# A change to a kernel

A Trainium2 kernel in raw Bass. Each change is traced through the code before it is run; then its result is given, and at the end why.

## The inputs

From the reference program:

~~~python
D_MODEL = 1024
BATCH = 1
SEQ = 256
DEPTH = 2
POOL_GROUPS = 4
POOL_GROUP_DIM = 64
POOL_WINDOWS = (2, 4, 8, 16)
D_POOL = POOL_GROUPS * POOL_GROUP_DIM
D_CONV = 256
CONV_WIDTH = 31
N_HEADS = 8
N_KV_HEADS = 2
HEAD_DIM = 64
D_ATTN = N_HEADS * HEAD_DIM
D_KV = N_KV_HEADS * HEAD_DIM
IDX_HEADS = 8
IDX_DIM = 64
TOPK_MAX = 256
Q_BLOCK = 128
ROPE_THETA = 10000.0
N_BRANCH = 3
IN_SIZES = (D_POOL, 2 * D_CONV, D_ATTN, D_KV, D_KV, IDX_HEADS * IDX_DIM, IDX_DIM, IDX_HEADS, N_BRANCH * D_MODEL)
D_IN = sum(IN_SIZES)
D_FF = 2816
FFN_CONV_WIDTH = 3
LN_EPS = 1e-5
DEEPNORM_ALPHA = (2 * DEPTH) ** 0.25
DEEPNORM_BETA = (8 * DEPTH) ** -0.25
DEPTH_2 = 4
GRID_W = 64
CTX_LEN = 256
N_MIXERS = 3
MIX_WIDTH = D_MODEL
A_HEADS = 16
A_KV_HEADS = 4
A_GROUP = A_HEADS // A_KV_HEADS
A_IN = A_HEADS * HEAD_DIM + 2 * A_KV_HEADS * HEAD_DIM + MIX_WIDTH
B_HEADS = MIX_WIDTH // HEAD_DIM
WIN_H = 8
WIN_W = 16
B_IN = 3 * B_HEADS * HEAD_DIM + MIX_WIDTH
C_V_DIM = 2 * HEAD_DIM
def setup_inputs(seed=0):
    out = dict(first_inputs(seed))
    for name, value in second_inputs(seed + 1).items():
        if name != "x":
            out[name + "_2"] = value
    return out
def setup_inputs(seed=0):
    import zlib
    import numpy as np
    out = dict(_drawn_inputs(seed))
    spreads = {}
    factors = {'b_in': 5.788,
     'conv_dw_b': 7.286,
     'conv_ln_g': 8.0,
     'conv_ln_b': 8.0,
     'ffn_dw_b': 6.487,
     'norm_g_2': 8.0,
     'ada_b_2': 7.906,
     'a_q_g_2': 8.0,
     'a_k_g_2': 8.0,
     'b_q_g_2': 8.0,
     'b_k_g_2': 8.0,
     'b_rpb_2': 8.0,
     'c_q_g_2': 8.0,
     'c_k_g_2': 8.0,
     'c_lam_q1_2': 64.0,
     'c_lam_k1_2': 64.0,
     'c_lam_q2_2': 7.067,
     'c_lam_k2_2': 8.0,
     'c_subln_g_2': 8.0}
    for name, (base, spread) in spreads.items():
        noise = np.random.default_rng([zlib.crc32(name.encode()), seed]).standard_normal(out[name].shape)
        drawn = base * np.exp(spread * noise) if base else spread * noise
        out[name] = __import__('jax').numpy.asarray(drawn.astype(out[name].dtype))
    for name, factor in factors.items():
        out[name] = (out[name] * factor).astype(out[name].dtype)
    return out
~~~

## The kernel

This version passes the check below. Parts that the changes do not touch are left out, as marked.

~~~python
from contextlib import ExitStack
import math
import concourse.bass as bass
import numpy as np
from concourse import mybir
P = 128
D = 1024
KC = D // P
T = 256
C = 256
N2 = T + C
DEPTH = 2
DEPTH2 = 4
HD = 64
# ... lines 15 to 17 left out
D_FF = 2816
FC = D_FF // P
NG = 3 * KC
TOPK = 64
ALPHA = (2 * DEPTH) ** 0.25
LN_EPS = 1e-5
# ... lines 24 to 27 left out
GRID_W = 64
# ... lines 29 to 32 left out
FILL = [2, 2, 2, 2, 2]
# ... lines 34 to 48 left out
def const_layout():
    at, out = 0, {}
    def put(name, w):
        nonlocal at
        out[name] = (at, w)
        at += w
# ... lines 55 to 71 left out
CL, NC_COLS = const_layout()
N_TILES = DEPTH * (5 + 1 + 4 + 2 + 5 + NG + KC + KC + 2 * FC + FC) + DEPTH2 * 24 + sum(
    2 * n_kv_chunks(k) + 3 * KC for k in KINDS)
def tile_plan():
    plan, at = "", {}
    def put(name, l, kinds):
# ... lines 78 to 93 stand in the diff
        put("v", L, "R" * nk)
        put("k", L, "P" * nk)
        put("qz", L, "PP" * KC)
        put("last", L, "RRRR" * FILL_SLOT[L])
        put("w_out", L, "P" * KC)
    assert len(plan) == N_TILES
    return plan, at
PLAN, AT = tile_plan()
SPLIT_NO = np.cumsum([k != "R" for k in PLAN]) - 1
def build_program(nc, wall, consts, pos, x_in, ctx_in, nbias, y_out):
    F = mybir.dt.float32
# ... lines 105 to 109 left out
    with ExitStack() as stack:
# ... lines 111 to 125 left out
        x2 = sb("x2", [P, KC, N2])
# ... lines 127 to 131 left out
        g_hi = split_buffer("g_hi", [KC, T], 0)
        g_lo = split_buffer("g_lo", [KC, T], 2048)
# ... lines 134 to 147 left out
        d1 = sb("d1", [P, KC, T])
        sq = sb("sq", [P, 4, N2])
        sq8 = sq[:, :, :].rearrange("p a (b t) -> p (a b) t", b=2)
        rstd = sb("rstd", [P, N2])
        sc_c = sb("sc_c", [P, 2 * KC])
        th_c = sb("th_c", [P, 2 * KC])
        ada = sb("ada", [P, DEPTH2, 24, 2])
        mod = sb("mod", [P, KC, 2])
        raw = sb("raw", [P, 2, N2])
        shf = sb("shf", [P, 2, N2])
        rot = sb("rot", [P, 2, N2])
        pt = sb("pt", [P, 2, N2])
        pr = sb("pr", [P, 3, N2])
# ... lines 161 to 169 left out
        qT = d1[:, 4:8, :].rearrange("p (s a) t -> p s (a t)", s=2)
        W1 = TAPS - 1 + T
        cpad = r1f[:, 0:2 * W1].rearrange("p (j t) -> p j t", j=2)
# ... lines 173 to 179 stand in the diff
        relu = raw[:, :, 0:384]
        e1 = shf[:, :, 0:384]
        yev = pt
        mev = rot
        fst = d1[:, 0:6, :]
        posi, ki32 = d1[:, 5, :].bitcast(I32), d1[:, 6, :].bitcast(I32)
# ... lines 186 to 200 left out
        sbk = [psum(f"score{i}") for i in range(2)]
        tb = psum("tbank")
        ob = psum("obank")
        st = psum("stat")
        def cc(name, i=0, n=1):
            o, _ = CL[name]
            return cst[:, o + i:o + i + n]
        def cw(name):
            o, w = CL[name]
            return cst[:, o:o + w]
# ... lines 211 to 217 stand in the diff
            s_ready s_relu relu_used score_ready s_max exp_done t_ready t_read o_ready o_read oT_ready
            y_evac y_gated merged_ready mix_evac mix_used ff_evac ff_conv ff_tanh ff_ready
            k_sq ss_ready rk_ready q_sq qss_ready qss_read rq_ready z_evac zs_ready gated_ready comb_ready
            oss_ready ors_ready osb_ready nb_used v_ready k_used lam_sum lam_exp gs_ready yo_evac yo_used st_read""".split()
        S = {n: sem(n) for n in names}
# ... lines 223 to 234 left out
        def units(kind, need_ctx):
            tiles = (0, 1, 2) if need_ctx else (0, 1)
# ... lines 237 to 249 left out
        def rbase(L):
            return 10 * DEPTH + kbase(L) + KC * L
# ... lines 252 to 254 left out
            return KC * len(units(KINDS[L], L < DEPTH2 - 1))
        def ebase(L):
# ... lines 257 to 263 stand in the diff
            if s < 16 * DEPTH:
                l, i = s // 16, s % 16
# ... lines 266 to 269 left out
            else:
                eng.wait_ge(S["exp_done"], s - 16 * DEPTH + 8 * DEPTH + 1)
        @block.sync
        def _(sp):
# ... lines 274 to 278 left out
            sp.dma_start(x2[:, :, T:N2], ctx_in).then_inc(S["ctx_in"], 16)
# ... lines 280 to 287 left out
            for m in range(0, KC, 2):
                sp.wait_ge(S["x2_ready"], (DEPTH2 - 1) * KC + m + 2)
                sp.dma_start(y_out[:, m:m + 2, :], x2[:, m:m + 2, 0:T]).then_inc(S["out_done"], 16)
            sp.wait_ge(S["out_done"], 16 * KC // 2)
        @block.tensor
        def _(pe):
            n = dict(tile=0, g=0, s=0, t=0, o=0, h=0, ada=0)
            c_vec = sc_c[:, :].rearrange("p (k v) -> p k v", v=2)
            def tile(after=0):
                t = n["tile"] + after
# ... lines 298 to 303 stand in the diff
            def tile_done(ins):
                t = n["tile"]
                ins.then_inc(slot_used[t % RING] if PLAN[t] == "R" else S["split_done"], 1)
                n["tile"] += 1
# ... lines 308 to 311 left out
            def bank():
                g = n["g"]
                if g >= 3:
# ... lines 315 to 329 stand in the diff
                    pass
            def h_wait(k):
                pe.wait_ge(S["h_ready"], (n["h"] - 1) * KC + k + 1)
            def ada_row():
                out = bank()
                for j in range(4):
                    w = tile()
                    for k in range(KC):
                        ins = pe.matmul(out[0:2, j * P:(j + 1) * P], c_vec[:, k, :], w[:, k, :],
                                        start=(k == 0), stop=(k == KC - 1))
                        if k < KC - 1:
                            yield
                    tile_done(ins)
                    yield
            def ada_columns():
                r = n["ada"]
                n["ada"] += 1
# ... lines 347 to 362 stand in the diff
                        pe.wait_ge(S["consts_in"], 16)
                    if i:
                        pe.wait_ge(S["r_ready"], (i - 1) * KC + m + 1)
                    ins = pe.matmul(st[:, 0:T], cw("ones_d"), r1[:, m, :], start=(m == 0), stop=(m == KC - 1))
# ... lines 367 to 384 stand in the diff
                for t in range(2):
                    for k in range(KC):
                        ins = pe.matmul(out[:, t * P:(t + 1) * P], x2[:, k, t * P:(t + 1) * P], w[:, k, :],
# ... lines 388 to 464 left out
                for m in range(KC):
# ... lines 466 to 474 left out
                    out = bank()
# ... lines 476 to 479 left out
                    tile_done(ins)
# ... lines 481 to 490 stand in the diff
                        slot = m * FC + k
                        if m == 0:
                            pe.wait_ge(S["ff_ready"], l * FC + k + 1)
                        if slot % KC == 0:
                            w = tile()
# ... lines 496 to 502 stand in the diff
            def transpose_bank(src, blocks):
                if n["t"]:
                    pe.wait_ge(S["t_read"], n["t"])
                for j in range(blocks):
                    ins = pe.transpose(tb[:, j * P:(j + 1) * P], src(j), ident)
                ins.then_inc(S["t_ready"], 1)
                n["t"] += 1
            def block2(L):
# ... lines 511 to 513 left out
                for m in range(KC):
                    pe.wait_ge(S["x2_sq"], L * KC + m + 1)
                    ins = pe.matmul(st[:, :], cw("ones_d"), sq[:, m % 4, :], start=(m == 0), stop=(m == KC - 1))
                    ins.then_inc(S["sq_summed"], 1)
# ... lines 518 to 521 left out
                def ones_head(j):
# ... lines 523 to 525 left out
                    pe.matmul(st[:, :], cw("ones_head"), sq[:, j % 2, :], start=True, stop=True).then_inc(S["ss_ready"], 1)
                pe.wait_ge(S["h_full"], (6 + L) * KC)
# ... lines 528 to 538 left out
                for j in range(nk):
                    run(chunk(h(N2), N2, h_wait if j == 0 else None))
# ... lines 541 to 654 left out
                for m in range(2):
                    if m == 0:
                        pe.wait_ge(S["gated_split"], (L + 1) * KC)
# ... lines 658 to 666 stand in the diff
        @block.scalar
        def _(act):
            n = dict(tile=0, g=0, step=0, ada=0, row=0, hi=0)
            def seq(ins):
# ... lines 671 to 679 stand in the diff
                        act.wait_ge(slot_used[t % RING], t // RING + 1)
                    else:
                        act.wait_ge(S["split_done"], int(SPLIT_NO[t]) + 1)
                n["g"] += 1
                return gb[(n["g"] - 1) % 3]
            def hi_parts(last):
                while n["hi"] <= min(last, N_TILES - 1):
                    t = n["hi"]
                    n["hi"] += 1
                    if PLAN[t] != "R":
                        q = int(SPLIT_NO[t])
                        act.wait_ge(wslot[t % RING], 16 * (t // RING + 1))
                        if q >= SPLITS:
                            act.wait_ge(S["split_done"], q - SPLITS + 1)
# ... lines 694 to 700 stand in the diff
            def ada_columns_out():
                r = n["ada"]
                n["ada"] += 1
                act.wait_ge(S["ada_col"], r + 1)
                b = op(0)
# ... lines 706 to 737 stand in the diff
                    act.activation(raw[:, R % 2, 0:T], b[:, 0:T], ACT.Identity, bias=cc(name, j)).then_inc(S["raw_ready"], 1)
                    act.wait_ge(S["raw_ready"], R + 1)
                    act.sem_inc(S["bank_read"], 1)
# ... lines 741 to 746 stand in the diff
                act.sem_inc(S["vw_evac"], 1)
                for j in range(2):
                    b = op()
                    seq(act.activation(zt[:, j, 0:T], b[:, 0:T], ACT.Identity, bias=half[:, l, 2 * j:2 * j + 1], scale=0.5))
                    act.sem_inc(S["bank_read"], 1)
                    b = op()
                    seq(act.activation(zt[:, j, T:2 * T], b[:, 0:T], ACT.Tanh, bias=half[:, l, 2 * j + 1:2 * j + 2], scale=0.5))
                    act.sem_inc(S["bank_read"], 1)
                    act.sem_inc(S["conv_ab"], 1)
                for j in range(2):
                    b = op()
                    seq(act.activation(upool[:, j, 16:16 + T], b[:, 0:T], ACT.Identity, bias=cc(f"b_pool{l}", j)))
                    act.sem_inc(S["bank_read"], 1)
                act.sem_inc(S["pool_in"], 1)
# ... lines 761 to 763 left out
                for i in range(NG):
                    if i < 8:
# ... lines 766 to 770 left out
                        act.activation(relu[:, i % 2, :], sbk[i % 2][:, 0:384], ACT.Relu).then_inc(S["s_relu"], 1)
# ... lines 772 to 780 left out
                    act.activation(gates[:, i, :], b[:, 0:T], ACT.Tanh, bias=half[:, l, 4 + i:5 + i], scale=0.5)\
                        .then_inc(S["bank_read"], 1)
# ... lines 783 to 792 left out
                    if i == 10:
# ... lines 794 to 796 left out
                        act.activation(zh[:, 0, 0:T], rstd[:, 0:T], ACT.Square).then_inc(S["crstd"], 1)
# ... lines 798 to 803 left out
                for m in range(KC):
# ... lines 805 to 808 left out
                    act.activation(yev[:, m % 2, :], b[:, :], ACT.Copy, scale=0.5).then_inc(S["bank_read"], 1)
                    n["g"] += 1
                    b = gb[(n["g"] - 1) % 3]
                    seq(act.activation(mev[:, m % 2, 0:T], b[:, 0:T], ACT.Copy, scale=0.5))
                    act.sem_inc(S["bank_read"], 1)
                    act.sem_inc(S["y_evac"], 1)
                for m in range(KC):
# ... lines 816 to 837 stand in the diff
                    act.wait_ge(S["ff_ready"], J - 1)
                act.activation(sbk[J % 2][:, 0:T], fst[:, 2 * (J % 3), :], ACT.Tanh, scale=0.5).then_inc(S["ff_tanh"], 1)
            def residual_chunk(l, which, m, tiles):
                M = (2 * l + which) * KC + m
                b = op(tiles)
                if M >= 2:
                    act.wait_ge(S["r_ready"], M - 1)
                seq(act.activation(pt[:, m % 2, 0:T], b[:, 0:T], ACT.Copy))
                act.sem_inc(S["bank_read"], 1)
                act.sem_inc(S["mix_evac"], 1)
            def block2(L):
# ... lines 849 to 854 left out
                for m in range(KC):
                    if L == 0:
                        act.wait_ge(S["h_full"], 4 * KC + m + 1)
                        act.wait_ge(S["ctx_in"], 16)
                    else:
                        act.wait_ge(S["x2_ready"], (L - 1) * KC + m + 1)
                    if m >= 4:
                        act.wait_ge(S["sq_summed"], L * KC + m - 3)
                    act.activation(sq[:, m % 4, :], x2[:, m, :], ACT.Square).then_inc(S["x2_sq"], 1)
                act.wait_ge(S["sq_summed"], (L + 1) * KC)
                seq(act.activation(lnv, st[:, :], ACT.Ln, bias=EPC[:, 1:2]))
                seq(act.activation(rstd[:, :], lnv, ACT.Exp, scale=-0.5))
                act.activation(zh[:, 0, :], rstd[:, :], ACT.Square).then_inc(S["rstd_ready"], 1)
                for m in range(KC):
                    act.wait_ge(S["normed"], (5 + L) * KC + m + 1)
                    act.activation(h2[:, m, 0:T], h2[:, m, 0:T], ACT.Identity, bias=ada[:, L, m, 0:1], scale=mod[:, m, 0:1])\
                        .then_inc(S["h_full"], 1)
                for _ in range(FILL_RMS[L]):
                    ada_row_out()
                act.wait_ge(S["h_full"], (6 + L) * KC)
                for m in range(KC):
                    act.wait_ge(S["h_ctx"], L * KC + m + 1)
                    act.activation(h_hi[:, m, :], h2[:, m, :], ACT.Copy).then_inc(S["h_hi_ready"], 1)
                def evac_qk(R, dst_sq, gain, signal, N):
# ... lines 879 to 882 left out
                    act.activation(raw[:, R % 2, 0:N], b[:, 0:N], ACT.Identity, scale=gain).then_inc(S["raw_ready"], 1)
                    act.wait_ge(S["raw_ready"], R + 1)
                    act.sem_inc(S["bank_read"], 1)
                    act.sem_inc(signal, 1)
                def rk(j):
# ... lines 888 to 893 left out
                    act.activation(zh[:, j % 2, :], zt[:, j % 2, :], ACT.Square).then_inc(S["rk_ready"], 1)
                for j in range(nk):
                    b = op()
                    seq(act.activation(vv[:, :, j * P:(j + 1) * P], b[:, :].rearrange("p (t n) -> p t n", t=4), ACT.Copy))
                    act.sem_inc(S["bank_read"], 1)
                    act.sem_inc(S["v_ready"], 1)
# ... lines 900 to 908 left out
                def evac_z(c):
# ... lines 910 to 915 left out
                    act.sem_inc(S["bank_read"], 1)
                    act.sem_inc(S["z_evac"], 1)
# ... lines 918 to 950 left out
                for m in range(KC):
                    b = op()
                    M = L * KC + m
                    if M >= 2:
                        act.wait_ge(S["x2_ready"], M - 1)
                    if need_ctx:
                        act.activation(rot[:, m % 2, T:N2], b[:, T:N2], ACT.Copy, scale=ada[:, L, 16 + m, 1:2])
                    seq(act.activation(rot[:, m % 2, 0:T], b[:, 0:T], ACT.Copy, scale=ada[:, L, 16 + m, 0:1]))
                    act.sem_inc(S["bank_read"], 1)
                    act.sem_inc(S["yo_evac"], 1)
            act.wait_ge(S["rope_args"], 1)
            act.activation(cos1, d1[:, 0, :], ACT.Sin)
            act.activation(sin1, d1[:, 1, :], ACT.Sin).then_inc(S["rope_tab"], 1)
# ... lines 964 to 972 stand in the diff
        def _(dve):
            n = dict(step=0, t=0, o=0, h=0, lo=0)
            def split_to(last):
                lo_parts(dve, "D", last, n)
            def seq(ins):
                n["step"] += 1
                ins.then_inc(S["dve_step"], 1)
                dve.wait_ge(S["dve_step"], n["step"])
            def refine(y, y2, mean_sq, scale, eps, read=None):
                x = zs[:, 0, 0:y.shape[1]]
                ins = dve.tensor_scalar(x, mean_sq, scale, eps, ALU.mult, ALU.add)
                seq(ins)
                if read:
                    dve.sem_inc(S[read], 1)
                seq(dve.scalar_tensor_tensor(y2, y2, -0.5, x, ALU.mult, ALU.mult))
                seq(dve.scalar_tensor_tensor(y, y2, 1.5, y, ALU.add, ALU.mult))
            def layer_norm(i, g_name, b_name=None):
                dve.wait_ge(S["mean_ready"], i + 1)
# ... lines 991 to 1010 stand in the diff
                    dve.wait_ge(S["sin_mul"], turned(R) - 1)
                dve.stream_shuffle(shf[:, R % 2, 0:N], raw[:, R % 2, 0:N], [(i + 16) % 32 for i in range(32)]).then_inc(S["shuffled"], 1)
                seq(dve.tensor_tensor(dst, raw[:, R % 2, 0:N], cos, ALU.mult))
                dve.sem_inc(S["raw_used"], 1)
            def rope_end(R, N, dst, scale=None):
# ... lines 1016 to 1024 left out
            def block1(l):
                seq(dve.memset(cpad[:, :, 0:TAPS - 1], 0.0))
                dve.memset(upool[:, :, 0:16], 0.0).then_inc(S["pads"], 1)
                first = AT["heads", l]
# ... lines 1029 to 1044 left out
                for i in range(NG):
# ... lines 1046 to 1073 left out
                    if i == 9:
# ... lines 1075 to 1077 left out
                        dve.tensor_tensor(cacc[:, 1, :], cacc[:, 1, :], st[:, 0:T], ALU.subtract).then_inc(S["conv_centred"], 1)
# ... lines 1079 to 1097 left out
                    if 0 <= u - 1 < 8:
# ... lines 1099 to 1103 left out
                        dve.tensor_copy(pt[:, v % 2, 0:384], tb[:, 0:384]).then_inc(S["t_read"], 1)
# ... lines 1105 to 1124 left out
                for half_ in range(2):
                    dve.wait_ge(S["t_ready"], n["t"] + 1)
                    seq(dve.tensor_copy(oT1[:, 2 * half_:2 * half_ + 2, :], tb[:, :].rearrange("p (c t) -> p c t", c=2)))
                    dve.sem_inc(S["t_read"], 1)
                    n["t"] += 1
                dve.sem_inc(S["oT_ready"], 1)
# ... lines 1131 to 1144 left out
                for j in range(FC):
                    J = l * FC + j
                    for v in range(2):
# ... lines 1148 to 1154 left out
                        dve.sem_inc(S["bank_read"], 1)
                        if v == 0:
                            dve.sem_inc(S["ff_conv"], 1)
# ... lines 1158 to 1163 left out
            def ff_gate(l, J, j):
# ... lines 1165 to 1171 left out
                dve.tensor_tensor(ff_lo[:, j, :], ff, ff_hi[:, j, :].bitcast(F), ALU.subtract).then_inc(S["ff_ready"], 1)
            def residual(l, which, m):
                M = (2 * l + which) * KC + m
                split_to((AT["down", l] + (m * FC + FC - 1) // KC if which else AT["w_o", l] + m) + AHEAD)
                dve.wait_ge(S["h_full"], (2 * l + which + 1) * KC)
                dve.wait_ge(S["mix_evac"], M + 1)
                dve.scalar_tensor_tensor(r1[:, m, :], x2[:, m, 0:T], ALPHA, pt[:, m % 2, 0:T], ALU.mult, ALU.add).then_inc(S["r_ready"], 1)
            def block2(L):
# ... lines 1180 to 1184 left out
                bias = cst[:, CL["ada_b"][0] + 24 * L:CL["ada_b"][0] + 24 * L + 24]
                dve.wait_ge(S["ada_evac"], 6 * L + 4)
# ... lines 1187 to 1191 left out
                dve.wait_ge(S["rstd_ready"], 5 + L + 1)
                refine(rstd[:, :], zh[:, 0, :], st[:, :], 1.0, EPS)
                for m in range(KC):
                    dve.tensor_tensor(h2[:, m, :], x2[:, m, :], rstd[:, :], ALU.mult).then_inc(S["normed"], 1)
                for m in range(KC):
                    dve.wait_ge(S["h_hi_ready"], n["h"] * KC + m + 1)
                    dve.tensor_tensor(h_lo[:, m, :], h2[:, m, :], h_hi[:, m, :].bitcast(F), ALU.subtract).then_inc(S["h_ready"], 1)
# ... lines 1199 to 1212 left out
                for j in range(nk):
                    R = rbase(L) + j
# ... lines 1215 to 1235 left out
                def biggest(c, u):
# ... lines 1237 to 1245 left out
                    if kind == "B" and t < 2:
# ... lines 1247 to 1252 left out
                        if t == 1:
                            dve.sem_inc(S["nb_used"], 1)
# ... lines 1255 to 1280 left out
                def group(c, u):
# ... lines 1282 to 1291 left out
                    dve.tensor_copy(pt[:, g % 2, :], tb[:, :]).then_inc(S["t_read"], 1)
                    n["t"] += 1
                def output(c, u):
# ... lines 1295 to 1313 left out
                    if u == NU - 1:
                        if kind == "C":
                            output_squares(c)
                        else:
                            dve.sem_inc(S["osb_ready"], 1)
# ... lines 1319 to 1336 left out
                def gate_out(c):
# ... lines 1338 to 1341 left out
                    dve.sem_inc(S["t_read"], 1)
                    dve.sem_inc(S["gated_ready"], 1)
                def place(c):
                    return (c + nk) % KC
                def split_gated(c):
                    x = gated[:, place(c), 0:NQ]
                    seq(dve.tensor_copy(h_hi[:, c, 0:NQ], x))
                    dve.tensor_tensor(h_lo[:, c, 0:NQ], x, h_hi[:, c, 0:NQ].bitcast(F), ALU.subtract).then_inc(S["gated_split"], 1)
# ... lines 1350 to 1389 left out
                for m in range(KC):
                    dve.wait_ge(S["yo_evac"], L * KC + m + 1)
                    dve.tensor_tensor(x2[:, m, 0:NQ], x2[:, m, 0:NQ], rot[:, m % 2, 0:NQ], ALU.add).then_inc(S["x2_ready"], 1)
# ... lines 1393 to 1416 left out
            dve.sem_inc(S["rope_args"], 1)
# ... lines 1418 to 1423 left out
            dve.sem_inc(S["lam_sum"], 1)
            seq(dve.tensor_scalar(GS, cc("subln"), 0.5 * (1 - LAMBDA_INIT), None, ALU.mult))
            dve.wait_ge(S["lam_exp"], 1)
            seq(dve.tensor_tensor(LAM[:, 4:5], LAM[:, 3:4], LAM[:, 2:3], ALU.subtract))
# ... lines 1428 to 1430 left out
            dve.tensor_scalar(sc_c[:, :], sc_c[:, :], 0.5, None, ALU.mult).then_inc(S["c_ready"], 1)
            dve.wait_ge(S["rope_tab"], 1)
# ... lines 1433 to 1438 stand in the diff
            for L in range(DEPTH2):
                block2(L)
        @block.gpsimd
        def _(pool):
            n = dict(step=0, lo=0)
            def seq(ins):
                n["step"] += 1
                ins.then_inc(S["pool_step"], 1)
                pool.wait_ge(S["pool_step"], n["step"])
            def sin_mul(R, N, sin):
                pool.wait_ge(S["shuffled"], turned(R) + 1)
                if R >= 2:
                    pool.wait_ge(S["roped"], R - 1)
# ... lines 1452 to 1461 stand in the diff
                u = upool
                a, b = ptmp[:, 0, :], ptmp[:, 1, :]
# ... lines 1464 to 1485 left out
                        yield
                seq(pool.tensor_tensor(pmix[:, 0, :], pmix[:, 0, :], u[:, 0, 16:E], ALU.subtract))
# ... lines 1488 to 1494 stand in the diff
                seq(pool.tensor_tensor(v1, pt[:, 0, 0:272], cw(f"vwi_b{l}"), ALU.add))
                pool.tensor_scalar(wi, v1[:, 2 * P:2 * P + 16], (HD * 8) ** -0.5, None, ALU.mult).then_inc(S["v1_ready"], 1)
                sums = window_sums(l)
                for j in range(5, 10):
                    split_to(AT["heads", l] + 12 + j - 5 + AHEAD)
# ... lines 1500 to 1508 left out
                for m in range(KC):
# ... lines 1510 to 1512 left out
                    seq(pool.tensor_tensor(x, x, zh[:, m % 2, 0:T], ALU.add))
# ... lines 1514 to 1520 stand in the diff
                nk = n_kv_chunks(kind)
# ... lines 1522 to 1528 left out
                if kind == "B":
                    pool.wait_ge(S["h_full"], 6 * KC)
                    for head in range(4):
                        load_bias(head)
                for m in range(KC):
                    pool.wait_ge(S["normed"], (5 + L) * KC + m + 1)
                    pool.tensor_scalar(h2[:, m, T:N2], h2[:, m, T:N2], mod[:, m, 1:2], ada[:, L, m, 1:2], ALU.mult, ALU.add).then_inc(S["h_ctx"], 1)
# ... lines 1536 to 1549 left out
                def z_side(c):
# ... lines 1551 to 1555 left out
                    pool.tensor_tensor(zs[:, c % 2, 0:NQ], zs[:, c % 2, 0:NQ], zh[:, c % 2, 0:NQ], ALU.add).then_inc(S["zs_ready"], 1)
# ... lines 1557 to 1591 left out
def pack_weights(a):
    tiles = []
    ada = [a["ada_w_2"][L][:, m * P:(m + 1) * P] for L in range(DEPTH2) for m in range(24)]
# ... lines 1595 to 1601 stand in the diff
        w = a["w_in"][l]
# ... lines 1603 to 1608 stand in the diff
                tiles.append(w_tile(w[:, OFF_CONV + o + j * P:OFF_CONV + o + (j + 1) * P]))
        for j in range(2):
            tiles.append(w_tile(w[:, OFF_POOL + j * P:OFF_POOL + (j + 1) * P]))
        tiles.append(w_tile(w[:, OFF_K + two]))
        for c in range(4):
            tiles.append(w_tile(w[:, OFF_Q + q1[c]]))
        for i in range(NG):
            tiles.append(w_tile(w[:, OFF_G + i * P:OFF_G + (i + 1) * P]))
        rows = np.concatenate(head_cols(PAIRS1))
        for m in range(KC):
            s = slice(m * P, (m + 1) * P)
# ... lines 1620 to 1634 stand in the diff
        w = a[f"{kind.lower()}_w_in_2"][seen[kind]]
# ... lines 1636 to 1647 left out
        rows = np.concatenate(cols)
# ... lines 1649 to 1663 left out
def pack_consts(a):
    out = np.zeros((P, NC_COLS), np.float32)
    def put(name, v):
        o, w = CL[name]
        v = np.asarray(v)
        out[:, o:o + w] = v.reshape(v.shape[0], -1) if v.ndim > 1 else np.broadcast_to(v.reshape(P, 1) if v.size == P and w == 1 else v, (P, w))
    put("ident", np.eye(P)); put("ones_d", np.full((P, P), 1 / D)); put("ones_c", np.full((P, P), 1 / 256))
    heads = np.kron(np.eye(2), np.ones((HD, HD)))
# ... lines 1672 to 1723 left out
def pack_neighbour_bias(rpb):
    t = np.arange(T)
    row, col = t // GRID_W, t % GRID_W
# ... lines 1727 to 1753 left out
~~~

## The check

Each version is built for the chip and then run in the instruction-level simulator with its race detector on. The run must end, and the outputs must be finite and agree with the reference within bounds. A version can fail by a data race, a semaphore race, a deadlock, NaN or inf, wrong values, a read of memory that it has not written, or a refusal by the build. The simulator fills memory that was never written with NaN and refuses most reads of bytes that still belong to an earlier tile. The race detector takes semaphore waits and drains, with what follows from them, as order. Queue order serves between TensorE's matmuls and transposes, except in the row-tile case below; on another engine it does not order a compute instruction's write after an earlier compute instruction's read, whatever the distance. It also counts as data races, when nothing orders them, two engines on one PSUM bank and 32-partition quadrant, reads included; two matmuls from different row tiles of one tiling mode into one bank and quadrant; and two Pool instructions in which different Q7 cores both read or both write the same 16 partitions, the cores being counted from each operand's start partition. A wait on an engine's compute instruction covers its earlier compute instructions. Most reads of SBUF or PSUM bytes last written under another tensor's name are refused, padding included.

## Change 1, to the kernel above

~~~diff
--- before.py
+++ after.py
@@ -78,16 +78,19 @@
         nonlocal plan
         at[name, l] = len(plan)
         plan += kinds
-    put("ln", 0, "RRRR" * FILL[0])
+    def after_norm(i, name, l, kinds):
+        nonlocal plan
+        plan += kinds[:2] + "RRRR" * FILL[i]
+        at[name, l] = len(plan) - 2
+        plan += kinds[2:]
     for l in range(DEPTH):
-        put("heads", l, "DDDDD" + "R" + "D" * 11)
+        after_norm(2 * l, "heads", l, "DDDDD" + "R" + "D" * 11)
         put("gates", l, "P" * NG)
         put("out", l, "R" * KC)
         put("w_o", l, "D" * KC)
-        put("ln", 1 + 2 * l, "RRRR" * FILL[1 + 2 * l])
-        put("up", l, "PP" * FC)
+        after_norm(1 + 2 * l, "up", l, "PP" * FC)
         put("down", l, "D" * FC)
-        put("ln", 2 + 2 * l, "RRRR" * FILL[2 + 2 * l])
+    put("ln", 2 * DEPTH, "RRRR" * FILL[2 * DEPTH])
     for L, kind in enumerate(KINDS):
         nk = n_kv_chunks(kind)
         put("rms", L, "RRRR" * FILL_RMS[L])
@@ -173,7 +176,6 @@
         cacc = r1f[:, 576:576 + 2 * T].rearrange("p (j t) -> p j t", j=2)
         upool = r1f[:, 1100:1100 + 2 * (16 + T)].rearrange("p (j t) -> p j t", j=2)
         ypool, yconv, oT1 = d1[:, 0:2, :], d1[:, 2:4, :], d1[:, 4:8, :]
-        ada_rows = shf
         pmix = zs[:, :, 0:T]
         ptmp = zh[:, :, 0:272]
         score = eb[:, 0, 0:384]; amask = eb[:, 1, 0:384]
@@ -211,7 +213,7 @@
         ident = cw("ident")
         names = """ss_used pads consts_in pos_in x_in ctx_in bias_in0 bias_in1 bias_in2 bias_in3 out_done
             hi_ready split_done h_hi_ready h_full h_ctx ada_gate gated_split bank_read act_step dve_step pool_step dve_setup pool_setup rope_args rope_tab c_tanh c_ready half_ready
-            mean_ready centred squared var_ready sq_summed rstd_ready normed h_ready r_ready x2_ready x2_sq ada_evac ada_row ada_col
+            mean_ready centred squared var_ready var_read sq_summed rstd_ready normed h_ready r_ready x2_ready x2_sq ada_evac ada_row ada_col
             raw_ready shuffled sin_mul roped raw_used vw_evac v1_ready
             conv_ab conv_in conv_done cmean conv_centred csq cvar crstd conv_n conv_t yconv_ready
             pool_in pool_mixed pool_mm ypool_ready
@@ -257,7 +259,12 @@
             return 8 * DEPTH + sum(n_units(i) for i in range(L))
         def up_bank(l, i):
             before = 2 * FILL[0] + l * (17 + NG + 2 * KC + KC + 2 * FILL[1] + 2 * FC + KC + 2 * FILL[2])
-            return (before + 17 + NG + 2 * KC + KC + 2 * FILL[1 + 2 * l] + i) % 3
+            rows = FILL[1 + 2 * l] * (1 if i < 3 else 2)
+            return (before + 17 + NG + 2 * KC + KC + rows + i) % 3
+        def ada_rows(r):
+            return (pr[:, 1:3, :] if r < sum(FILL) else shf)[0:2, r % 2, :]
+        def nrm(m):
+            return (sbk[0], sbk[1], tb, st)[m % 4][:, (m // 4) * T:(m // 4) * T + T]
         def wait_scores_read(eng, s):
             if s < 0:
                 return
@@ -298,6 +305,8 @@
                 if PLAN[t] == "R":
                     pe.wait_ge(wslot[t % RING], 16 * (t // RING + 1))
                     return ring[:, t % RING, :, :]
+                return split_tile(t)
+            def split_tile(t):
                 pe.wait_ge(slot_used[t % RING], t // RING + 1)
                 q = int(SPLIT_NO[t]) % SPLITS
                 return w_hi[:, q, :, :], w_lo[:, q, :, :]
@@ -315,15 +324,18 @@
                     pe.wait_ge(S["bank_read"], g - 2)
                 n["g"] += 1
                 return gb[g % 3]
-            def chunk(rhs, N, wait=None):
-                w, out = tile(), bank()
+            def chunk(rhs, N, wait=None, at=None):
+                w, out = tile() if at is None else split_tile(at), bank()
                 for k in range(KC):
                     if wait:
                         wait(k)
                     ins = product(out[:, 0:N], w, k, rhs(k), k == 0, k == KC - 1)
                     if k < KC - 1:
                         yield
-                tile_done(ins)
+                if at is None:
+                    tile_done(ins)
+                else:
+                    ins.then_inc(S["split_done"], 1)
                 yield
             def run(gen):
                 for _ in gen:
@@ -347,16 +359,17 @@
                 out = bank()
                 pe.wait_ge(S["ada_row"], r + 1)
                 for j in range(4):
-                    ins = pe.transpose(out[:, 2 * j:2 * j + 2], ada_rows[0:2, r % 2, j * P:(j + 1) * P], ident[0:2, 0:2])
+                    ins = pe.transpose(out[:, 2 * j:2 * j + 2], ada_rows(r)[:, j * P:(j + 1) * P], ident[0:2, 0:2])
                 ins.then_inc(S["ada_col"], 1)
-            def fill(rows):
-                for r in range(rows):
-                    run(ada_row())
-                    if r:
-                        ada_columns()
-                if rows:
-                    ada_columns()
-            def layer_norm(i):
+            def layer_norm(i, first=None):
+                h = lambda k: (g_hi[:, k, :], g_lo[:, k, :])
+                at = n["tile"]
+                if first:
+                    n["tile"] += 2
+                ada = (_ for r in range(FILL[i]) for _ in ada_row())
+                def ada_part(steps):
+                    for _ in range(steps):
+                        next(ada, None)
                 for m in range(KC):
                     if i == 0 and m == 0:
                         pe.wait_ge(S["x_in"], 16)
@@ -367,18 +380,31 @@
                 ins.then_inc(S["mean_ready"], 1)
                 if i == 0:
                     pe.wait_ge(S["c_ready"], 1)
-                fill(1)
+                ada_part(KC)
                 for m in range(KC):
                     pe.wait_ge(S["squared"], i * KC + m + 1)
                     ins = pe.matmul(ob[:, 0:T], cw("ones_d"), sq8[:, m, :], start=(m == 0), stop=(m == KC - 1))
-                ins.then_inc(S["var_ready"], 1)
-                fill(FILL[i] - 1)
-                if i < 2 * DEPTH:
-                    n["h"] += 1
+                    if m == KC - 1:
+                        ins.then_inc(S["var_ready"], 1)
+                    ada_part(1)
+                if not first:
+                    run(ada)
+                    for _ in range(FILL[i]):
+                        ada_columns()
+                    return
+                n["h"] += 1
+                ada_part(3 * KC)
+                for _ in chunk(h, T, h_wait, at):
+                    ada_part(3)
+                run(ada)
+                run(chunk(h, T, None, at + 1))
+                run(chunk(h, T))
+                for _ in range(FILL[i]):
+                    ada_columns()
             def block1(l):
                 h = lambda k: (g_hi[:, k, :], g_lo[:, k, :])
-                run(chunk(h, T, h_wait))
-                for _ in range(4):
+                layer_norm(2 * l, True)
+                for _ in range(2):
                     run(chunk(h, T))
                 w, out = tile(), bank()
                 pe.wait_ge(S["h_full"], (2 * l + 1) * KC)
@@ -481,10 +507,10 @@
                 for m in range(KC):
                     run(chunk(lambda k: (m_hi[:, k, :], m_lo[:, k, :]), T,
                               (lambda k: pe.wait_ge(S["merged_ready"], l * KC + k + 1)) if m == 0 else None))
-                layer_norm(1 + 2 * l)
-                for j in range(2 * FC):
+                layer_norm(1 + 2 * l, True)
+                for j in range(3, 2 * FC):
                     assert n["g"] % 3 == up_bank(l, j)
-                    run(chunk(h, T, h_wait if j == 0 else None))
+                    run(chunk(h, T))
                 for m in range(KC):
                     out = bank()
                     for k in range(FC):
@@ -496,7 +522,6 @@
                         ins = product(out[:, 0:T], w, slot % KC, (ff_hi[:, k, :], ff_lo[:, k, :]), k == 0, k == FC - 1)
                         if slot % KC == KC - 1:
                             tile_done(ins)
-                layer_norm(2 + 2 * l)
             def index_or_exp_free(s):
                 if s >= 2:
                     wait_scores_read(pe, s - 2)
@@ -658,9 +683,9 @@
                     tile_done(product(out[m][:, 0:NQ], w[m], k, (h_hi[:, k, 0:NQ], h_lo[:, k, 0:NQ]), False, True))
                 for m in range(2, KC):
                     run(chunk(h(NQ), NQ))
-            layer_norm(0)
             for l in range(DEPTH):
                 block1(l)
+            layer_norm(2 * DEPTH)
             for L in range(DEPTH2):
                 block2(L)
             assert n["tile"] == N_TILES
@@ -671,9 +696,11 @@
                 n["step"] += 1
                 ins.then_inc(S["act_step"], 1)
                 act.wait_ge(S["act_step"], n["step"])
-            def op(tiles=1):
+            def op(tiles=1, at=None):
                 n["tile"] += tiles
-                if tiles:
+                if at is not None:
+                    act.wait_ge(S["split_done"], int(SPLIT_NO[at]) + 1)
+                elif tiles:
                     hi_parts(n["tile"] - 1 + AHEAD)
                     t = n["tile"] - 1
                     if PLAN[t] == "R":
@@ -694,7 +721,7 @@
                         act.activation(w_hi[:, q % SPLITS, :, :], ring[:, t % RING, :, :], ACT.Copy).then_inc(S["hi_ready"], 1)
             def ada_row_out():
                 b = op(4)
-                seq(act.activation(ada_rows[0:2, n["row"] % 2, :], b[0:2, :], ACT.Copy))
+                seq(act.activation(ada_rows(n["row"]), b[0:2, :], ACT.Copy))
                 act.sem_inc(S["bank_read"], 1)
                 act.sem_inc(S["ada_row"], 1)
                 n["row"] += 1
@@ -706,32 +733,42 @@
                 seq(act.activation(ada[:, :, :, :].rearrange("p l m v -> p (l m v)")[:, r * 8:(r + 1) * 8], b[:, 0:8], ACT.Copy))
                 act.sem_inc(S["bank_read"], 1)
                 act.sem_inc(S["ada_evac"], 1)
-            def fill(rows):
-                for r in range(rows):
-                    ada_row_out()
-                    if r:
-                        ada_columns_out()
-                if rows:
+            def ada_columns_all(rows):
+                act.wait_ge(S["bank_read"], n["g"])
+                for _ in range(rows):
                     ada_columns_out()
-            def layer_norm(i, b_name):
+            def layer_norm(i, b_name, first=True):
+                act.preload_act_table_set("natural_log_exp_and_others")
+                if first:
+                    n["tile"] += 2
+                    hi_parts(n["tile"] - 1)
                 for m in range(KC):
                     act.wait_ge(S["centred"], i * KC + m + 1)
                     act.activation(sq8[:, m, :], d1[:, m, :], ACT.Square).then_inc(S["squared"], 1)
-                fill(1)
                 act.wait_ge(S["var_ready"], i + 1)
                 seq(act.activation(lnv[:, 0:T], ob[:, 0:T], ACT.Ln, bias=EPC[:, 0:1]))
+                act.sem_inc(S["var_read"], 1)
                 seq(act.activation(rstd[:, 0:T], lnv[:, 0:T], ACT.Exp, scale=-0.5))
                 act.activation(zh[:, 0, 0:T], rstd[:, 0:T], ACT.Square).then_inc(S["rstd_ready"], 1)
-                fill(FILL[i] - 1)
                 for m in range(KC):
                     act.wait_ge(S["normed"], i * KC + m + 1)
-                    if i < 2 * DEPTH:
-                        act.activation(g_hi[:, m, :], d1[:, m, :], ACT.Identity, bias=cc(b_name, m)).then_inc(S["h_hi_ready"], 1)
+                    if first:
+                        act.activation(g_hi[:, m, :], nrm(m), ACT.Identity, bias=cc(b_name, m)).then_inc(S["h_hi_ready"], 1)
                     else:
-                        act.activation(x2[:, m, 0:T], d1[:, m, :], ACT.Identity, bias=cc(b_name, m)).then_inc(S["h_full"], 1)
+                        act.activation(x2[:, m, 0:T], nrm(m), ACT.Identity, bias=cc(b_name, m)).then_inc(S["h_full"], 1)
+                for _ in range(FILL[i]):
+                    ada_row_out()
+                if first:
+                    act.wait_ge(S["h_ready"], (i + 1) * KC)
+                    for m in range(KC):
+                        act.activation(x2[:, m, 0:T], nrm(m), ACT.Identity, bias=cc(b_name, m)).then_inc(S["h_full"], 1)
+                else:
+                    ada_columns_all(FILL[i])
             def block1(l):
+                layer_norm(2 * l, f"ln2_b{l - 1}" if l else "ln_in_b")
+                early = n["tile"] - 2 - 4 * FILL[2 * l]
                 def plain(name, j, k):
-                    b = op()
+                    b = op(0, early + k) if k < 2 else op()
                     R = 10 * l + k
                     if R >= 2:
                         act.wait_ge(S["raw_used"], R - 1)
@@ -741,6 +778,8 @@
                 plain(f"b_ki{l}", 0, 0)
                 for j in range(4):
                     plain(f"b_qi{l}", j, 1 + j)
+                    if j == 1:
+                        ada_columns_all(FILL[2 * l])
                 b = op()
                 seq(act.activation(pt[:, 0, 0:272], b[:, 0:272], ACT.Copy))
                 act.sem_inc(S["bank_read"], 1)
@@ -816,22 +855,24 @@
                     residual_chunk(l, 0, m, 1)
                 layer_norm(1 + 2 * l, f"ln1_b{l}")
                 act.wait_ge(S["h_full"], (2 * l + 2) * KC)
+                early = n["tile"] - 2 - 4 * FILL[1 + 2 * l]
                 for j in range(FC):
                     J = l * FC + j
                     for v in range(2):
-                        b = op()
+                        b = op(0, early + v) if j == 0 else op()
                         e = 2 * (J % 3) + v
                         if J >= 3:
                             act.wait_ge(S["ff_ready"], J - 2)
                         act.activation(fst[:, e, :], b[:, 0:T], ACT.Identity, bias=cc(f"ffn_b{l}", v * FC + j),
                                        scale=cc(f"ffn_w{l}", 3 * (v * FC + j) + 2)).then_inc(S["ff_evac"], 1)
+                        if j == 1 and v == 0:
+                            ada_columns_all(FILL[1 + 2 * l])
                     if j:
                         ff_tanh(J - 1)
                 ff_tanh(l * FC + FC - 1)
                 base = n["tile"]
                 for m in range(KC):
                     residual_chunk(l, 1, m, (m * FC + FC - 1) // KC + 1 - (n["tile"] - base))
-                layer_norm(2 + 2 * l, f"ln2_b{l}")
             def ff_tanh(J):
                 act.wait_ge(S["ff_conv"], J + 1)
                 if J >= 2:
@@ -964,9 +1005,9 @@
             act.wait_ge(S["lam_sum"], 1)
             act.activation(LAM[:, 2:4], LAM[:, 0:2], ACT.Exp).then_inc(S["lam_exp"], 1)
             act.activation(th_c[:, :], cw("c"), ACT.Tanh, scale=0.5).then_inc(S["c_tanh"], 1)
-            layer_norm(0, "ln_in_b")
             for l in range(DEPTH):
                 block1(l)
+            layer_norm(2 * DEPTH, f"ln2_b{DEPTH - 1}", False)
             for L in range(DEPTH2):
                 block2(L)
         @block.vector
@@ -991,20 +1032,23 @@
                 for m in range(KC):
                     dve.tensor_tensor(d1[:, m, :], r1[:, m, :], st[:, 0:T], ALU.subtract).then_inc(S["centred"], 1)
                 dve.wait_ge(S["centred"], (i + 1) * KC)
-                dve.wait_ge(S["squared"], (i + 1) * KC)
+                dve.wait_ge(S["var_read"], i + 1)
+                x, rs = st[:, 0:T], ob[:, T:2 * T]
+                seq(dve.tensor_scalar(x, ob[:, 0:T], LN_EPS, None, ALU.add))
                 dve.wait_ge(S["rstd_ready"], i + 1)
-                refine(rstd[:, 0:T], zh[:, 0, 0:T], ob[:, 0:T], 1.0, LN_EPS)
-                for m in range(KC):
-                    dve.scalar_tensor_tensor(d1[:, m, :], d1[:, m, :], cc(g_name, m), rstd[:, 0:T], ALU.mult, ALU.mult)\
-                        .then_inc(S["normed"], 1)
-                if b_name is None:
-                    return
-                split_to(AT["ln", i] + 4 * FILL[i] + 1)
-                for m in range(KC):
+                seq(dve.scalar_tensor_tensor(x, zh[:, 0, 0:T], -0.5, x, ALU.mult, ALU.mult))
+                seq(dve.scalar_tensor_tensor(rs, x, 1.5, rstd[:, 0:T], ALU.add, ALU.mult))
+                def low(m):
                     dve.wait_ge(S["h_hi_ready"], n["h"] * KC + m + 1)
-                    dve.scalar_tensor_tensor(g_lo[:, m, :], d1[:, m, :], cc(b_name, m), g_hi[:, m, :].bitcast(F), ALU.add, ALU.subtract)\
+                    dve.scalar_tensor_tensor(g_lo[:, m, :], nrm(m), cc(b_name, m), g_hi[:, m, :].bitcast(F), ALU.add, ALU.subtract)\
                         .then_inc(S["h_ready"], 1)
-                n["h"] += 1
+                for m in range(KC):
+                    dve.scalar_tensor_tensor(nrm(m), d1[:, m, :], cc(g_name, m), rs, ALU.mult, ALU.mult).then_inc(S["normed"], 1)
+                    if b_name and m:
+                        low(m - 1)
+                if b_name:
+                    low(KC - 1)
+                    n["h"] += 1
             def rope_start(R, N, cos, dst):
                 dve.wait_ge(S["raw_ready"], R + 1)
                 if turned(R) >= 2:
@@ -1433,6 +1477,7 @@
             dve.wait_ge(S["x_in"], 16)
             seq(dve.tensor_scalar(sin1, sin1, cc("rope_sign"), None, ALU.mult))
             dve.sem_inc(S["dve_setup"], 1)
+            split_to(1)
             layer_norm(0, "ln_in_g", "ln_in_b")
             for l in range(DEPTH):
                 block1(l)
@@ -1452,10 +1497,6 @@
                 pool.tensor_tensor(rot[:, R % 2, 0:N], shf[:, R % 2, 0:N], sin, ALU.mult).then_inc(S["sin_mul"], 1)
             def split_to(last):
                 lo_parts(pool, "P", last, n)
-            def stream(i, b_name):
-                for m in range(KC):
-                    pool.wait_ge(S["normed"], i * KC + m + 1)
-                    pool.tensor_scalar(x2[:, m, 0:T], d1[:, m, :], cc(b_name, m), None, ALU.add).then_inc(S["h_full"], 1)
             def window_sums(l):
                 pool.wait_ge(S["pool_in"], l + 1)
                 pool.wait_ge(S["pads"], l + 1)
@@ -1488,7 +1529,6 @@
                 yield
                 pool.tensor_tensor(pmix[:, 1, :], pmix[:, 1, :], u[:, 1, 16:E], ALU.subtract).then_inc(S["pool_mixed"], 1)
             def block1(l):
-                stream(2 * l, f"ln2_b{l - 1}" if l else "ln_in_b")
                 for j in range(5):
                     sin_mul(10 * l + j, T, sin1)
                 pool.wait_ge(S["vw_evac"], l + 1)
@@ -1514,7 +1554,6 @@
                     seq(pool.tensor_tensor(x, x, zh[:, m % 2, T:2 * T], ALU.add))
                     seq(pool.tensor_copy(m_hi[:, m, :], x))
                     pool.tensor_tensor(m_lo[:, m, :], x, m_hi[:, m, :].bitcast(F), ALU.subtract).then_inc(S["merged_ready"], 1)
-                stream(2 * l + 1, f"ln1_b{l}")
                 split_to(AT["down", l])
             def block2(L):
                 kind, need_ctx = KINDS[L], L < DEPTH2 - 1
@@ -1595,7 +1634,6 @@
     def fill(n):
         for _ in range(n):
             tiles.append(w_tile(ada.pop(0)))
-    fill(4 * FILL[0])
     q1 = head_cols(PAIRS1, ROPE_ORDER)
     two = np.concatenate([ROPE_ORDER, HD + ROPE_ORDER])
     for l in range(DEPTH):
@@ -1603,6 +1641,8 @@
         tiles.append(w_tile(w[:, OFF_KI + np.concatenate([ROPE_ORDER, ROPE_ORDER])]))
         for c in range(4):
             tiles.append(w_tile(w[:, OFF_QI + c * P + two]))
+            if c == 0:
+                fill(4 * FILL[2 * l])
         tiles.append(w_tile(w[:, OFF_V:OFF_V + P]))
         for j in range(2):
             for o in (0, 256):
@@ -1620,15 +1660,16 @@
             tiles.append(w_tile(np.concatenate([a["w_pool_out"][l][:, s], a["w_conv_out"][l][:, s], a["w_attn_out"][l][rows][:, s]])))
         for m in range(KC):
             tiles.append(w_tile(a["w_o"][l][:, m * P:(m + 1) * P]))
-        fill(4 * FILL[1 + 2 * l])
         for j in range(FC):
             for v in range(2):
                 o = v * D_FF + j * P
                 tiles.append(w_tile(a["w_up"][l][:, o:o + P]))
+            if j == 0:
+                fill(4 * FILL[1 + 2 * l])
         wd = a["w_down"][l].reshape(FC, P, KC, P).transpose(2, 0, 1, 3).reshape(KC * FC, P, P)
         for t in range(FC):
             tiles.append(wd[t * KC:(t + 1) * KC].transpose(1, 0, 2).reshape(P, KC * P))
-        fill(4 * FILL[2 + 2 * l])
+    fill(4 * FILL[2 * DEPTH])
     seen = {"A": 0, "B": 0, "C": 0}
     for L, kind in enumerate(KINDS):
         fill(4 * FILL_RMS[L])
~~~

### Trace

1. The hunks in order.
 - Tile plan: `after_norm` emits the first two head/up tiles, then the ada tiles, then the rest. "ln" remains only at the end.
 - `ada_rows` moves from `shf` to `pr[:, 1:3, :]` for `r < sum(FILL)`; new semaphore `var_read`.
 - `up_bank` is recounted; `nrm(m)` names PSUM `sbk[0]`, `sbk[1]`, `tb`, `st`, two halves of 256 columns each.
 - PE: `split_tile`, `chunk(..., at)`, and a `layer_norm` that interleaves ada rows with the variance and the first chunk.
 - ACT: `op(..., at)`, `ada_columns_all`, table preload, normed values read from `nrm(m)`, x2 written by ACT; block1 uses `early`.
 - DVE: variance refined in `st`/`ob`, normed results written to `nrm(m)`, `low` interleaved; `split_to(1)`.
 - Pool: `stream` removed. Packing: ada tiles moved.

2. Does the packing follow the plan? `FILL = [2, 2, 2, 2, 2]`, so each norm has 8 ada tiles. Plan for l=0: heads 0 and 1, ada 2 to 9, head 10 onward. The packing appends KI, QI c=0, then `fill(8)`, then c=1. These agree. `at[name, l] = len(plan) - 2` gives heads = 8, so heads+2 = 10, the third head tile. Indices from 2 up stay right.

3. Do PE and ACT agree on the rotating banks? One `ada_row` yields 4 x 8 = 32 steps, so two rows are 64. PE spends 8 (`ada_part(KC)`), 8 in the variance loop, and 24 (`3 * KC`), which is 40. Row 0 took bank g0 and row 1 took g1 at step 33. The first chunk takes g2 and its 8 yields spend 24 more, totalling 64. Then come at+1 in g3, the third chunk in g4, and columns in g5 and g6. ACT takes rows g0, g1, `plain` k=0 at g2, k=1 at g3, k=2 (j=1) at g4, then two columns. They match.

4. For up, `up_bank` gives offsets 2, 3, 4 for i=0..2 and 4+3=7 for i=3. PE stands at 7 after the columns, so the assertion holds. Tile counting: `n["tile"] += 2` on both engines, then 8 by `op(4)` twice. `early = 10 - 2 - 8 = 0` for the first norm, and the next `op()` has tile 10. Matching.

5. Can the early split tiles wedge the ring? ACT calls `hi_parts(n["tile"] - 1)`, which makes tiles 0 and 1, and DVE calls `split_to(1)` before its first norm. PE waits for tiles 0 and 1 only in the first chunk. PE's h wait needs `h_ready`, from DVE, which needs `h_hi_ready` from ACT, which needs `normed`; nothing in that chain waits on the later chunk. For later norms the depth of `AHEAD` and the body of `lo_parts` are left out, so no printed line shows a cycle.

6. Does `ada_columns_all` hang on `bank_read >= n["g"]`? In block1 ACT has incremented for every earlier op. In up it stands after j=1, v=0, and DVE increments `bank_read` after each v from `ff_evac`. The placement of `ff_gate` inside the left-out lines decides whether DVE could need a later tanh first; no printed line shows that it does.

7. New DVE operands. `tensor_scalar(x, ob[:, 0:T], ...)` has one PSUM input. `x` with `zh` has one, `x` with `rstd` has one, `d1` with `rs` has one, and `low` has `nrm(m)` with SBUF `g_hi`. The Trainium skill's PSUM page permits at most one PSUM tensor input to a VectorE instruction, and all the writes into PSUM are fp32. Legal.

8. The banks of the variance. ACT reads `ob[:, 0:T]` with Ln, and `seq` holds until it completes before `var_read`. DVE waits `var_read` and then reads `ob`. The write of `rs` into `ob[:, T:2T]` follows on the same wait. `x` overwrites `st[:, 0:T]` after the `centred` wait covers its last reads. `nrm(3)` overwrites `x`, whose last read is in the seq'd computation of `rs`. Closed.

9. Normed writes for i = 0..3, where b_name is set. DVE writes nrm(0), nrm(1), low(0), nrm(2), low(1), nrm(3), low(2), nrm(4) in `sbk[0]`. low(2) waits for ACT's third `h_hi_ready`, which covers ACT's read of nrm(0) in `sbk[0]`. ACT can at that time be in nrm(3), which is `st`. For nrm(7) in `st`, low(5) covers nrm(3). ACT's second pass waits `h_ready` for all 8, so it never meets DVE's `low` reads. Closed by those two waits.

10. After that pass, who touches the same banks? PE's `pe.wait_ge(S["h_full"], (2 * l + 1) * KC)` stands before the V tile in block1, and thus before later use of `tb`, `sbk` and `st`. In the feed-forward ACT itself writes `sbk`, after its `h_full` wait. The removed Pool `stream` only produced `h_full`, which ACT now produces 8 at a time per norm.

11. Normed writes for i = 4. ACT is called with `layer_norm(2 * DEPTH, ..., False)`, and its `first` False branch never increments `h_hi_ready`. The old ACT likewise skipped it for i = 4, while old DVE returned on `b_name is None`; therefore the last DVE call, whose line is left out, has no b_name (with one, `low` would wait for increments that do not come).
 With no b_name, the loop on DVE is eight bare `scalar_tensor_tensor(nrm(m), ...)` with no wait between them.

12. What orders DVE's m=4 against ACT's m=0? DVE m=0 writes `sbk[0][:, 0:256]` and raises `normed` to 33. ACT waits 33 and reads that range of `sbk[0]`. DVE m=4 writes `sbk[0][:, 256:512]`. DVE waits on nothing from ACT after `rstd_ready`, so ACT's read precedes or follows m=4 only by timing. The columns are disjoint, yet the Trainium skill's PSUM page says collisions are by bank and quadrant, not by address, and both instructions cover all 128 partitions. The same holds for m=5 against 1 in `sbk[1]`, 6 against 2 in `tb`, 7 against 3 in `st`.

13. Could another line close it? The old code wrote `d1` in SBUF here, where disjoint chunks are harmless. ACT's wait is on `normed` m+1 only, which orders DVE before ACT and never ACT before DVE. The `h_full` increments come later and DVE does not consult them inside the loop. The pair stays unordered.

14. Weighing: banks, tile counts and the interleaved norms trace clean, and the hidden lookahead gives no shown fault. The final norm has two engines on one PSUM bank and quadrant with no order, on every schedule. The forecast is a data race between VectorE's write of nrm(4) and ScalarE's read of nrm(0).

Verdict before the run: it fails with a data race (chance of passing: 9 in 100).

### Result

The version failed with a data race.

~~~text
PsumBankConflict: PSUM bank conflict (core 0): Activation READ(score0) and the earlier DVE WRITE(score0) both use PSUM bank 3, partitions 0-31, and nothing orders them: the earlier instruction is DVE instruction #1125 and engine Activation is only synchronized with DVE instructions through #1121.
Prior Instruction I-21246 : DVE TensorScalarPtr out=[dt.float32@score0_set+256:[[512, 128], [1, 256]]] in=[dt.float32@d1_set+1024:[[2048, 128], [1, 256]], dt.float32@cst_set+4228:[[4681, 128], [1, 1]], dt.float32@obank_set+256:[[512, 128], [1, 256]]] op0=AluOpType.mult reverse0=False op1=AluOpType.mult reverse1=False apply_transpose=False is_tensor_scalar_addr=False is_scalar_tensor_tensor=True is_tensor_tensor_scan=False negate_second_output=False  update:S[normed]++1
Current Instruction I-16421 : ACT Activation wait:S[normed]>=33 out=[dt.float32@x2_set:[[4096, 128], [1, 256]]] in=[dt.float32@score0_set:[[512, 128], [1, 256]], dt.float32@cst_set+4232:[[4681, 128], [1, 1]], 1, 0] func=ActivationFunctionType.Identity  update:S[h_full]++1
~~~

## Trying a fix

Step 12 found it: #1121 is m=0, raising `normed` to 33, and #1125 is m=4, writing `score0` at +256 (its `d1` offset 1024 is 4 × 256). A repair must hold m ≥ 4 until ScalarE's `h_full` increment for m-4, whose count is `i * KC + m - 3`.

~~~diff
--- before.py
+++ after.py
@@ -1044,4 +1044,6 @@
                         .then_inc(S["h_ready"], 1)
                 for m in range(KC):
+                    if b_name is None and m >= 4:
+                        dve.wait_ge(S["h_full"], i * KC + m - 3)
                     dve.scalar_tensor_tensor(nrm(m), d1[:, m, :], cc(g_name, m), rs, ALU.mult, ALU.mult).then_inc(S["normed"], 1)
                     if b_name and m:
~~~

Four norms give 32 `h_full` increments, so at i=4 the waits run from 33 to 36, and each covers ScalarE's read of the other half of the same bank. ScalarE needs only `normed` m+1 for that read, so no cycle arises. The first-norm path already has `low`. The remaining risk is a later fault in the second block, whose code is partly left out and which the race may have hidden. Chance of passing: 85 in 100.

The patched version passed the check.

The run confirms that the four waits, for `h_full` 33 to 36, supply the missing order and that nothing in the last norm deadlocks; the patched version was not run on a chip. The patch cures the fault with no more order than the shared banks need, and the normed values stay in PSUM. It gives up the overlap of the write of m with the read of m-4. The "must" in the text of the try is too strict. ScalarE's read of m below 4 could instead wait until `normed` counts `i * KC + m + 5`, which the write of m + 4 raises; that form was not run.

## Why change 1 failed

The rule is the one that step 12 takes from the PSUM skill page: two engines on one bank and quadrant at the same time collide, disjoint columns included, with error 1004 and mostly wrong reads. Before the change these lines kept the normed values in `d1`, which is SBUF, so the rule did not apply. A chip's results can be wrong whenever the two overlap in time; this version was not run on one.

The trace in hindsight. Steps 11 and 12 decided it: no `b_name` means no `low`, and ACT's wait orders only VectorE before ACT.

Step 14's "on every schedule" holds for the missing order, which is what it claims. Whether the two accesses overlap in time is a separate matter, which step 12 leaves to timing.

Three side statements are wrong, without effect on the verdict. Step 5 puts TensorE's waits for both early tiles in the first chunk; the wait for the second tile is in the second chunk, `chunk(h, T, None, at + 1)`. Step 6 says that in block1 ScalarE raised `bank_read` for every earlier op; that is true for l = 0 only, because before l = 1 VectorE raised it in the feed-forward of l = 0. Step 10 says that `stream` only produced `h_full`; it also wrote `x2`, which ScalarE now writes.

Steps 5 and 6 rested partly on left-out lines (`lo_parts`, `AHEAD`, `ff_gate`), and step 11 inferred the unprinted VectorE call. The pass of the patched version, which keeps these lines, settles in the simulator that no deadlock hides there.

To carry over. When results move from SBUF into PSUM, check every caller of the routine, including the one whose flag skips the inner waits: any two accesses by different engines to one bank and quadrant, reads and disjoint columns included, need an order one way or the other.
